# A change to a kernel

A Trainium2 kernel in raw Bass. Each change is traced through the code before it is run; then its result is given, and at the end why.

## The inputs

From the reference program:

~~~python
D_MODEL = 1024
BATCH = 1
SEQ = 128
DEPTH = 1
DEC_BATCH = 1
DEC_SEQ = 1024
PAST_LEN = 128
GRID_W = 64
CONV_WIDTH = D_MODEL // 2
MLSTM_HEADS = 4
MLSTM_DH = (D_MODEL // 2) // MLSTM_HEADS
MLSTM_W = MLSTM_HEADS * MLSTM_DH
MLSTM_CHUNK = 64
N_DIRS = 2
IN_COLS = 3 * CONV_WIDTH + 4 * MLSTM_W + 2 * N_DIRS * MLSTM_HEADS
PEER_HEADS = 8
PEER_DQ = 256
PEER_NKEYS = 128
PEER_N = PEER_NKEYS * PEER_NKEYS
PEER_TOPK = 16
PEER_BLOCK = 128
EPS = 1e-6
kernel_name = 'hymba_shortconv_bimlstm_peer_dit_step'
_drawn_inputs = setup_inputs
def setup_inputs(seed: int = 0) -> dict:
    key = jax.random.key(seed)
    ks = jax.random.split(key, 24)
    nrm = jax.random.normal
    D = D_MODEL
    f = jnp.float32
    return {
        'x_prompt': nrm(ks[0], (BATCH, SEQ, D), f),
        'x_sample': nrm(ks[1], (DEC_BATCH, DEC_SEQ, D), f),
        'state_C': 0.5 * nrm(ks[2], (DEC_BATCH, DEPTH, N_DIRS, MLSTM_HEADS, MLSTM_DH, MLSTM_DH), f),
        'state_n': 0.5 * nrm(ks[3], (DEC_BATCH, DEPTH, N_DIRS, MLSTM_HEADS, MLSTM_DH), f),
        'state_m': nrm(ks[4], (DEC_BATCH, DEPTH, N_DIRS, MLSTM_HEADS), f),
        'c': nrm(ks[5], (DEC_BATCH, D), f),
        'c_ctx': nrm(ks[6], (D,), f),
        'w_ada': 0.5 * D ** -0.5 * nrm(ks[7], (DEPTH, D, 6 * D), f),
        'b_ada': 0.01 * nrm(ks[8], (DEPTH, 6 * D), f),
        'g_norm1': 1.0 + 0.01 * nrm(ks[9], (DEPTH, D), f),
        'w_in': D ** -0.5 * nrm(ks[10], (DEPTH, D, IN_COLS), f),
        'b_igate': 0.1 * nrm(ks[11], (DEPTH, N_DIRS, MLSTM_HEADS), f),
        'b_fgate': 3.0 + 0.1 * nrm(ks[12], (DEPTH, N_DIRS, MLSTM_HEADS), f),
        'conv_w': 3.0 ** -0.5 * nrm(ks[13], (DEPTH, 3, CONV_WIDTH), f),
        'conv_b': 0.01 * nrm(ks[14], (DEPTH, CONV_WIDTH), f),
        'g_mlstm': 1.0 + 0.01 * nrm(ks[15], (DEPTH, MLSTM_HEADS, MLSTM_DH), f),
        'w_out': D ** -0.5 * nrm(ks[16], (DEPTH, D, D), f),
        'g_norm2': 1.0 + 0.01 * nrm(ks[17], (DEPTH, D), f),
        'peer_wq': D ** -0.5 * nrm(ks[18], (DEPTH, D, PEER_HEADS * PEER_DQ), f),
        'peer_k1': (PEER_DQ // 2) ** -0.5 * nrm(ks[19], (DEPTH, PEER_NKEYS, PEER_DQ // 2), f),
        'peer_k2': (PEER_DQ // 2) ** -0.5 * nrm(ks[20], (DEPTH, PEER_NKEYS, PEER_DQ // 2), f),
        'peer_u': D ** -0.5 * nrm(ks[21], (DEPTH, PEER_N, D), f),
        'peer_v': 0.3 * nrm(ks[22], (DEPTH, PEER_N, D), f),
        'g_final': 1.0 + 0.01 * nrm(ks[23], (D,), f),
    }
def setup_inputs(seed=0):
    import zlib
    import numpy as np
    out = dict(_drawn_inputs(seed))
    spreads = {}
    factors = {'state_C': 33.956,
     'state_n': 51.495,
     'state_m': 22.08,
     'g_norm1': 2.841,
     'conv_b': 44.738,
     'g_mlstm': 64.0,
     'g_norm2': 60.64,
     'g_final': 32.042}
    for name, (base, spread) in spreads.items():
        noise = np.random.default_rng([zlib.crc32(name.encode()), seed]).standard_normal(out[name].shape)
        drawn = base * np.exp(spread * noise) if base else spread * noise
        out[name] = __import__('jax').numpy.asarray(drawn.astype(out[name].dtype))
    for name, factor in factors.items():
        out[name] = (out[name] * factor).astype(out[name].dtype)
    return out
~~~

## The kernel

This version passes the check below. Parts that the changes do not touch are left out, as marked.

~~~python
from contextlib import ExitStack
import concourse.bass as bass
from concourse import mybir
ALU = mybir.AluOpType
ACT = mybir.ActivationFunctionType
F32 = mybir.dt.float32
U32 = mybir.dt.uint32
X = mybir.AxisListType.X
P = 128
D = 1024
KC = D // P
NT = 9
TOK = NT * P
BANK = 512
HEADS = 4
# ... lines 16 to 26 left out
def carry_wait(nc, t, engine):
    spot = t["carry"]
    if engine == "act":
        nc.scalar.copy(spot[:, 0:1], t["ident"][:, 0:1])
# ... lines 31 to 34 left out
def modulation_stage(nc, ctx, t, ident, hT, room, gates, g_in, started):
# ... lines 36 to 40 left out
    with ExitStack() as own:
        def sb(name, shape):
            return own.enter_context(nc.sbuf_tensor(name, shape, F32))
        def psum(name, shape):
            return own.enter_context(nc.psum_tensor(name, shape, F32))
        def sem(name):
            return ctx.enter_context(nc.semaphore(name))
# ... lines 48 to 50 left out
        xt, square, st = sb("xt", [P, NT, D]), sb("square", [P, D]), sb("st", [P, NT, 4])
        g1, gain, shift = sb("g1", [P, KC]), sb("gain", [P, KC, 2]), sb("shift", [P, KC, 2])
        diag = sb("rstd_diag", [P, NT, P])
# ... lines 54 to 57 left out
        x_in = t["x_in"] = [sem(f"x_in{i}") for i in range(NT)]
# ... lines 59 to 67 left out
        with nc.Block() as block:
            @block.sync
            def _(sp):
# ... lines 71 to 88 left out
                for i in range(2, NT):
# ... lines 90 to 100 left out
            def _(pool):
# ... lines 102 to 104 left out
                nc.gpsimd.affine_select(out=ident[:], in_=ident[:], compare_op=ALU.is_equal, fill=0.0,
                                        base=0, pattern=[[-1, P]], channel_multiplier=1).then_inc(started, 1)
            @block.scalar
            def _(act):
# ... lines 109 to 113 left out
                def evict_low(i):
                    act.wait_ge(turned, i + 1)
                    c = condition(i)
                    for k in range(HALF):
                        last = nc.scalar.activation(place(i, k), ps[i % FULL][:, k], ACT.Identity,
                                                    bias=shift[:, k, c:c + 1], scale=gain[:, k, c:c + 1])
# ... lines 120 to 123 left out
                for i in range(NT):
                    evict_low(i)
                    if i + 3 < NT:
                        root(i + 3)
            @block.tensor
            def _(pe):
# ... lines 130 to 160 left out
                for i in range(FULL, NT):
                    turn(i)
                    multiply(i + FIRST - FULL)
                for j in range(NT + FIRST - FULL, PIECES):
                    multiply(j)
            @block.vector
            def _(dve):
                def bias(j):
# ... lines 169 to 171 left out
                def scale(i):
                    dve.wait_ge(x_in[i], 16)
                    nc.vector.tensor_tensor_reduce(out=square[:], in0=xt[:, i], in1=xt[:, i], scale=1.0,
# ... lines 175 to 194 left out
                bias(0)
                bias(1)
                scale(0)
                scale(1)
                bias(2)
                bias(3)
                scale(2)
# ... lines 202 to 207 left out
                for j in range(2):
                    ks = slice(4 * j, 4 * j + 4)
                    column = ps_col[:, 2 + j, :].rearrange("p (q r) -> p q r", r=32)[:, :, 0:2]
                    nc.vector.scalar_tensor_tensor(out=gain[:, ks], in0=column, scalar=1.0,
                                                   in1=g1[:, ks].unsqueeze(2).to_broadcast([P, 4, 2]),
# ... lines 213 to 215 left out
                for i in range(NT):
                    evict_high(i)
                    if i + 3 < NT:
                        scale(i + 3)
                    if i:
                        bias(i + 3)
def mod_vector(t, cond, v):
    return t["mod"][cond, v * D:(v + 1) * D].partition_broadcast(P)
def context_stage(nc, ctx, t, ident, hT, gates, s, room):
    W = DH + 1
    HD = HEADS * DH
    NL = NT - 1
# ... lines 228 to 230 left out
    neg_u, decay, cols, masks, select = s["neg_u"], s["decay"], s["cols"], s["masks"], s["select"]
    conv, gm = s["conv"], s["gm"]
    h2 = s["ch2"]
    with ExitStack() as own:
        def sb(name, shape, dt=F32):
            return own.enter_context(nc.sbuf_tensor(name, shape, dt))
        def psum(name, shape):
            return own.enter_context(nc.psum_tensor(name, shape, F32))
        def sem(name):
            return ctx.enter_context(nc.semaphore(name))
# ... lines 241 to 249 left out
        chunks = lambda a: a.rearrange("h (c n) -> h c n", c=NT)
        cp = room[:, 11 * TOK:11 * TOK + KINDS * HD].rearrange("p (i h n) -> p i h n", i=KINDS, h=HEADS)
        ktok, sT, hsum = (sb(n, [P, HEADS, P])[:] for n in ("ctx_ktok", "ctx_sT", "ctx_hsum"))
        vtok = sb("ctx_vtok", [P, HEADS, W])[:]
        seen = vT[:].rearrange("p (d h n) -> p d h n", d=2, h=HEADS)
        kw = kT[:].rearrange("p (d h n) -> p d h n", d=2, h=HEADS)
# ... lines 256 to 258 left out
        ends, newm = sb("ends", [HEADS, 3, NT]), sb("newm", [HEADS, 2])
# ... lines 260 to 273 left out
        ps_cols = four[:, 3]
# ... lines 275 to 284 left out
        g_exp, g_turned, cols_ready, gp_taken = sem("g_exp"), sem("g_turned"), sem("cols_ready"), sem("gp_taken")
        consts, small_in, wo_in, vec_in = sem("c_consts"), sem("c_small_in"), sem("c_wo_in"), sem("c_vec_in")
        sides_done, sides_taken = sem("c_sides_done"), sem("c_sides_taken")
        spread, argued, exped = sem("c_spread"), sem("c_argued"), sem("c_exped")
        weighted, ready = sem("c_weighted"), sem("c_ready")
# ... lines 290 to 300 left out
        with nc.Block() as block:
# ... lines 302 to 337 left out
            def _(pool):
                nc.gpsimd.memset(select[:], 1.0)
                nc.gpsimd.memset(vtok[:, :, DH:W], 1.0)
                nc.gpsimd.memset(masks[:], 1.0)
                nc.gpsimd.iota(iota[:], pattern=[[1, TOPK]], base=0, channel_multiplier=0,
                               allow_small_or_imprecise_dtypes=True)
                pool.drain()
                nc.gpsimd.affine_select(out=masks[:, 0], in_=masks[:, 0], compare_op=ALU.is_ge, fill=0.0,
                                        base=0, pattern=[[1, P]], channel_multiplier=-1)
                nc.gpsimd.affine_select(out=masks[:, 1], in_=masks[:, 1], compare_op=ALU.is_ge, fill=0.0,
                                        base=0, pattern=[[-1, P]], channel_multiplier=1)
                nc.gpsimd.affine_select(out=select[:], in_=select[:], compare_op=ALU.is_equal, fill=0.0,
                                        base=0, pattern=[[-1, HEADS], [0, P]], channel_multiplier=1)
# ... lines 351 to 353 left out
            def _(pe):
# ... lines 355 to 387 left out
                def outer(d):
                    pe.wait_ge(weighted, d + 1)
                    if d:
                        pe.wait_ge(kv_taken, d)
                    for h in range(HEADS):
                        last = nc.tensor.matmul(wide(2)[:, h // 2, h % 2], kw[:, d, h], vtok[:, h], start=True,
                                                stop=True)
                    last.then_inc(kv_done, 1)
                def numerators(d):
                    pe.wait_ge(ready, d + 1)
                    pe.wait_ge(num_taken, d + 1)
                    for h in range(HEADS):
                        last = nc.tensor.matmul(wide(0)[:, h // 2, h % 2], seen[:, d, h], vtok[:, h], start=True,
# ... lines 401 to 405 left out
                for d in range(2):
                    for kind, src in enumerate((gmb, em)):
                        for c in range(NT):
                            at = ((d * 2 + kind) * NT + c) * HEADS
                            last = nc.tensor.transpose(ps_cols[:, at:at + HEADS], src[d][:, c * P:(c + 1) * P],
# ... lines 411 to 419 left out
                pe.wait_ge(cols_ready, 1)
# ... lines 421 to 473 left out
            def _(act):
                def gate_exps(d):
                    act.wait_ge(g_args, d + 1)
                    nc.scalar.activation(decay[:, d], decay[:, d], ACT.Exp)
                    nc.scalar.activation(em[d], em[d], ACT.Exp).then_inc(g_exp, 1)
                def take_head(n):
# ... lines 480 to 482 left out
                    nc.scalar.copy(cp[:, 0:3, h, :], src[:, 0:3])
                    nc.scalar.activation(cp[:, Q, h, :], src[:, Q], ACT.Copy, scale=float(DH) ** -0.5)
                    nc.scalar.copy(cp[:, K:OG + 1, h, :], src[:, K:OG + 1]).then_inc(head_taken, 1)
                act.wait_ge(g_forget, 1)
                for func, scale, bias in ((ACT.Abs, 1.0, 0.0), (ACT.Exp, -1.0, 0.0), (ACT.Ln, 1.0, 1.0)):
                    for d in range(2):
                        nc.scalar.activation(lg[d], gf[d] if func == ACT.Abs else lg[d], func, scale=scale, bias=bias)
                    act.drain()
                nc.scalar.copy(t["carry"][:, 0:1], ident[:, 0:1]).then_inc(g_log, 1)
                take_head(0)
                take_head(1)
                gate_exps(0)
                gate_exps(1)
                take_head(2)
                take_head(3)
                for b, out in ((0, ktok), (1, vtok[:, :, 0:DH]), (2, sT)):
                    act.wait_ge(sides_done, b + 1)
                    nc.scalar.copy(out, heads(b)).then_inc(sides_taken, 1)
# ... lines 501 to 508 stand in the diff
                act.drain()
                nc.scalar.activation(cp[:, OG], cp[:, OG], ACT.Sigmoid)
                for d in range(2):
                    act.wait_ge(kv_done, d + 1)
                    nc.scalar.copy(pairs(new[:, d]), wide(2)).then_inc(kv_taken, 1)
                act.wait_ge(h_meansq, 1)
                nc.scalar.activation(den[:, 1, :], den[:, 0, :], ACT.Sqrt).then_inc(h_rooted, 1)
                act.wait_ge(meansq, 1)
                nc.scalar.activation(st[:, 2:3], st[:, 1:2], ACT.Sqrt).then_inc(rooted, 1)
                act.wait_ge(turned, 1)
                nc.scalar.copy(h2T[:], four[:, 2:4].rearrange("p b (k n) -> p (b k) n", n=P)).then_inc(h2T_ready, 1)
                def take_query(h):
                    act.wait_ge(q_done, h + 1)
                    if h >= 2:
                        act.wait_ge(s_done, h - 1)
                    nc.scalar.copy(qs[:, h % 2], four[:, h % 2, 0:2 * P].rearrange("p (s n) -> p s n", s=2))\
                        .then_inc(q_copied, 1)
                def take_scores(h):
# ... lines 527 to 529 left out
                    nc.scalar.copy(sc[:], four[:, 2 + h % 2, 0:2 * P].rearrange("p (s n) -> p s n", s=2))\
                        .then_inc(s_copied, 1)
                def soften(h):
                    act.wait_ge(chosen, h + 1)
                    nc.scalar.activation(ex[:, h], best[:], ACT.Exp, bias=neg_best[:],
                                         accum_out=z[:, h:h + 1]).then_inc(softened, 1)
                take_query(0)
                for h in range(PH):
# ... lines 538 to 540 left out
                    if h == 4:
                        act.wait_ge(first_done, 2)
                        nc.scalar.copy(vT[:], pp[1][:]).then_inc(first_taken, 1)
                    if h == 6:
                        act.wait_ge(first_done, 3)
                        nc.scalar.copy(kT[:], pp[0][:]).then_inc(first_taken, 1)
# ... lines 547 to 550 left out
            def _(dve):
# ... lines 552 to 567 left out
                for d in range(2):
                    nc.vector.scalar_tensor_tensor(out=gf[d], in0=gf[d], scalar=0.0, in1=lg[d], op0=ALU.min,
                                                   op1=ALU.subtract)
                dve.drain()
                for d in range(2):
                    run = (lambda a: a) if d == 0 else (lambda a: a[:, ::-1])
                    end = P - 1 if d == 0 else 0
# ... lines 575 to 577 left out
                    nc.vector.tensor_tensor(gmb[d], gi[d], bsum, ALU.subtract)
# ... lines 579 to 583 left out
                    nc.vector.tensor_copy(ends[:, 0], chunks(top)[:, :, end])
                    nc.vector.tensor_copy(ends[:, 1], chunks(bsum)[:, :, end])
                    first = 1 if d == 0 else NT - 1
# ... lines 587 to 590 left out
                    src = slice(1, NT - 1) if d == 0 else slice(NT - 1, 1, -1)
                    dst = slice(2, NT) if d == 0 else slice(NT - 2, 0, -1)
# ... lines 593 to 595 left out
                    before = ends[:, 2, :].unsqueeze(2).to_broadcast([HEADS, NT, P])
# ... lines 597 to 599 left out
                    nc.vector.tensor_tensor(chunks(decay[:, d]), before, chunks(top), ALU.subtract)
                    dve.drain()
                    nc.vector.tensor_tensor(em[d], neg_u[:, d], bsum, ALU.subtract).then_inc(g_args, 1)
# ... lines 603 to 606 left out
                wide_tap = lambda j, n: tap(j).to_broadcast([P, HEADS, n])
                u, y = cp[:, XG], cp[:, CG]
                nc.vector.tensor_tensor(u, cp[:, CG], cp[:, XG], ALU.mult)
                dve.drain()
                nc.vector.tensor_tensor(y, u, wide_tap(1, P), ALU.mult)
                dve.drain()
                nc.vector.tensor_tensor(y, y, wide_tap(3, P), ALU.add)
                for j, to, frm in ((0, slice(1, None), slice(0, -1)), (2, slice(0, -1), slice(1, None))):
                    nc.vector.tensor_tensor(tmp[:, :, 0:P - 1], u[:, :, frm], wide_tap(j, P - 1), ALU.mult)
                    dve.drain()
                    nc.vector.tensor_tensor(y[:, :, to], y[:, :, to], tmp[:, :, 0:P - 1], ALU.add)
                    dve.drain()
                nc.vector.tensor_tensor(cat[:, 0:HEADS], cp[:, BG], y, ALU.mult)
                dve.wait_ge(consts, 1)
                dve.wait_ge(cols_ready, 1)
                for d in range(2):
# ... lines 623 to 629 stand in the diff
                dve.wait_ge(sides_taken, 3)
                for d in range(2):
                    end = P - 1 if d == 0 else 0
                    dve.wait_ge(exped, d + 1)
                    nc.vector.tensor_tensor(kw[:, d], ktok, seen[:, d, :, end:end + 1].to_broadcast([P, HEADS, P]),
                                            ALU.mult).then_inc(weighted, 1)
                    dve.drain()
                    nc.vector.tensor_tensor(seen[:, d], seen[:, d],
                                            masks[:, d, :].unsqueeze(1).to_broadcast([P, HEADS, P]), ALU.mult)
                    dve.drain()
                    nc.vector.tensor_tensor(seen[:, d], seen[:, d], sT, ALU.mult).then_inc(ready, 1)
                for d in range(2):
                    dve.wait_ge(num_done, d + 1)
                    two = lambda a: a.rearrange("p (b h) -> p b h", b=2)
                    tail = wide(0)[:, :, :, DH]
# ... lines 645 to 649 left out
                    nc.vector.tensor_tensor(den[:, 0, :], den[:, 0, :], cols[:, d, 1, 0, :], ALU.max)
# ... lines 651 to 653 left out
                    r = two(den[:, 1, :]).unsqueeze(3).to_broadcast([P, 2, 2, P])
# ... lines 655 to 668 left out
                nc.vector.tensor_tensor(hsum, hsum, den[:, 0, :].unsqueeze(2).to_broadcast([P, HEADS, P]), ALU.mult)\
                    .then_inc(h_ready, 1)
                dve.wait_ge(h_turned, 1)
                nc.vector.tensor_tensor(tmp[:], heads(2), gm[:].unsqueeze(2).to_broadcast([P, HEADS, P]), ALU.mult)
# ... lines 673 to 683 left out
                nc.vector.tensor_tensor_reduce(out=h2[:], in0=x1, in1=x1, scale=1.0, scalar=0.0,
# ... lines 685 to 694 left out
                for h in range(PH):
# ... lines 696 to 712 left out
                    nc.vector.tensor_tensor(cand.rearrange("p (a b) -> p a b", a=TOPK),
                                            val[:, 0, :].unsqueeze(2).to_broadcast([P, TOPK, TOPK]),
                                            val[:, 1, :].unsqueeze(1).to_broadcast([P, TOPK, TOPK]), ALU.add)
# ... lines 716 to 733 left out
                    nc.vector.tensor_tensor(onehot, iota[:].unsqueeze(1).to_broadcast([P, 2 * TOPK, TOPK]),
                                            flat.unsqueeze(2).to_broadcast([P, 2 * TOPK, TOPK]), ALU.is_equal)
                    dve.drain()
                    by_side = onehot.rearrange("p (s k) j -> p s k j", s=2)
                    nc.vector.tensor_tensor(by_side, by_side,
                                            ind[:].unsqueeze(2).to_broadcast([P, 2, TOPK, TOPK]), ALU.mult)
# ... lines 740 to 750 left out
BODY = ["ktok", "og", "vtok", "s", "u0", "a0", "cg", "kv0", "xg", "num0", "u1", "a1", "k", "kv1", "bg",
        "num1", "q", "v", "hT"]
NJ = len(BODY)
PROJ = {"cg": CG, "xg": XG, "bg": BG, "q": Q, "k": K, "v": V, "og": OG}
def region_of(name):
    return BODY.index(name) % 2
def left_out(h, name, region=None):
    if h < HEADS - 1:
        return 0
    return sum(BODY.index(x) < BODY.index(name) and region in (None, region_of(x)) for x in HANDED_ON)
def job_done(h, name):
    return h * NJ + (BODY.index(name) + 1 - left_out(h, name))
def region_free(h, name):
    r, j = region_of(name), BODY.index(name)
    before = sum(region_of(x) == r for x in BODY[:j])
    return r, h * sum(region_of(x) == r for x in BODY) + (1 + before - left_out(h, name, r))
def evicted(h, name):
    r, value = region_free(h, name)
    return r, value + 1
# ... lines 770 to 776 stand in the diff
            return own.enter_context(nc.sbuf_tensor(name, shape, F32))
        def sem(name):
            return ctx.enter_context(nc.semaphore(name))
        w, qT, kT, vT = s["w"], s["qT"], s["kT"], s["vT"]
        neg_u, decay, cols, masks, select = s["neg_u"], s["decay"], s["cols"], s["masks"], s["select"]
        conv, gm, ring = s["conv"], s["gm"], cx["ring"]
        by_tile = lambda a: a.rearrange("p (c n) -> p c n", c=NL)
# ... lines 784 to 789 stand in the diff
        y = sb("y", [P, NL * P])
        dec = sb("dec", [P, NL])
        den = sb("den", [P, 2, NL])
        mixed = sb("mixed_rows", [P, 2, NL * P])
        dot, gelu, wt, rz = sb("c_dot", [P, PH * TOPK]), sb("c_gelu", [P, PH * TOPK]), cx["wt"], sb("c_rz", [P, PH])
        acc = cx["acc"]
        region = [own.enter_context(nc.psum_tensor(f"region{r}", [P, 3 * BANK], F32)) for r in range(2)]
        w_in = s["w_in"]
        RS = cx["slots"]
        PICKS = PH * TOPK
        V_PICKS = sum(map(sum, BESIDE)) - PICKS
# ... lines 801 to 807 stand in the diff
        combined = sem("combined")
        mixed_out = [sem("conv_out"), sem("mlstm_out")]
        def wait_evicted(eng, h, name):
            r, value = evicted(h, name)
            eng.wait_ge(free[r], value)
        def reg(name):
            return region[region_of(name)]
        def toks(name):
            return reg(name)[:, 0:NL * P]
        def tiles(name):
            return reg(name)[:, 0:NL * P].rearrange("p (c n) -> p c n", c=NL)
        def wide(name):
            return reg(name)[:].rearrange("p (b n) -> p b n", b=3)[:, :, 0:3 * W].rearrange(
                "p b (c n) -> p b c n", c=3)
        def wide_at(name, c):
            return reg(name)[:, (c // 3) * BANK + (c % 3) * W:(c // 3) * BANK + (c % 3 + 1) * W]
        with nc.Block() as block:
            @block.sync
            def _(sp):
                def load_w(h, name):
                    sp.dma_start(w[:, PROJ[name]], t["w_in"][h, PROJ[name]]).then_inc(w_in[PROJ[name]], 16)
                def store_mixed(h, g, name):
                    wait_evicted(sp, h, name)
                    sp.dma_start(t["cat"][:, :, g * HEADS + h, :].rearrange("n p c -> p n c"),
                                 mixed[:, g].rearrange("p (n c) -> p n c", n=NL)).then_inc(mixed_out[g], 16)
# ... lines 833 to 835 left out
                for h in range(HEADS):
                    for name in BODY:
                        to = h + (2 if name in HANDED_ON else 1)
                        if name in PROJ and to < HEADS and not (name in HANDED_ON and h == HEADS - 1):
                            sp.wait_ge(jobs_done, job_done(h, name))
# ... lines 841 to 843 left out
                        if name == "num0":
                            sp.wait_ge(jobs_done, job_done(h, "num0"))
                            sp.dma_start(states[:, NL - 1], t["state"][1, h]).then_inc(state_in[1], 16)
                        elif name == "num1" and h < HEADS - 1:
                            sp.wait_ge(jobs_done, job_done(h, "num1"))
                            sp.dma_start(states[:, 0], t["state"][0, h + 1]).then_inc(state_in[0], 16)
                        elif name == "bg" and h == HEADS - 1:
                            sp.wait_ge(jobs_done, job_done(h, "bg"))
                            for a in range(2):
                                sp.dma_start(wo[:, :, a * BANK:(a + 1) * BANK],
                                             t["w_out"][:, :, a * BANK:(a + 1) * BANK]).then_inc(wo_in[a], 16)
                            sp.dma_start(gfin, t["g_final"].partition_broadcast(P)).then_inc(wo_in[1], 16)
                for d in range(2):
                    sp.wait_ge(mixed_out[d], 16 + 16 * HEADS)
            @block.gpsimd
            def _(pool):
                for r in range(2):
                    nc.gpsimd.memset(t["junk"][:, r:r + 1], 1.0).then_inc(free[r], 1)
                nc.gpsimd.memset(vtok[:, :, DH:W], 1.0)
# ... lines 863 to 869 stand in the diff
                    nc.gpsimd.indirect_dma_start(
                        out=ring[:, k % RS, :], out_offset=None, in_=t["uv_rows"],
                        in_offset=bass.IndirectOffsetOnAxis(ap=s["cexpert"][:, side, pick:pick + 1], axis=0),
                    ).then_inc(c_rows_in[k % RS], 16)
            @block.tensor
            def _(pe):
                def project(name, head, free_at):
                    pe.wait_ge(w_in[PROJ[name]], 16 * (HEADS + head))
                    pe.wait_ge(free[free_at[0]], free_at[1])
                    for k in range(KC):
                        for a, b in ((0, BANK), (BANK, NL * P)):
                            last = nc.tensor.matmul(reg(name)[:, a:b], w[:, PROJ[name], k, :], hT[:, k, P + a:P + b],
                                                    start=(k == 0), stop=(k == KC - 1))
                    last.then_inc(jobs_done, 1)
                def body(h):
                    def take(name):
                        r, value = region_free(h, name)
                        pe.wait_ge(free[r], value)
# ... lines 888 to 892 left out
                    def turn(name, src):
                        for c in range(NL):
                            last = nc.tensor.transpose(tiles(name)[:, c], src[:, c * P:(c + 1) * P], ident[:])
                        last.then_inc(jobs_done, 1)
                    take("ktok")
                    turn("ktok", kT)
# ... lines 899 to 902 left out
                    for c in range(NL):
                        last = nc.tensor.matmul(tiles("s")[:, c], kT[:, c * P:(c + 1) * P], qT[:, c * P:(c + 1) * P],
                                                start=True, stop=True)
                    last.then_inc(jobs_done, 1)
                    def spread_rows(d):
                        for src, name in ((neg_u, f"u{d}"), (decay, f"a{d}")):
# ... lines 909 to 912 left out
                            last.then_inc(jobs_done, 1)
                    def outer(d):
                        pe.wait_ge(weighted, h * 2 + (d + 1))
                        take(f"kv{d}")
                        for c in range(NL):
                            last = nc.tensor.matmul(wide_at(f"kv{d}", c), kw[:, c, :], vtok[:, c, :],
                                                    start=True, stop=True)
                        last.then_inc(jobs_done, 1)
                    def numerators(d):
                        pe.wait_ge(ready, h * 2 + (d + 1))
# ... lines 923 to 925 left out
                        for c in range(NL):
                            last = nc.tensor.matmul(wide_at(f"num{d}", c), seen[:, c, :], vtok[:, c, :],
# ... lines 928 to 930 left out
                        last.then_inc(jobs_done, 1)
                    spread_rows(0)
                    project_own("cg")
                    outer(0)
                    project_own("xg")
                    numerators(0)
                    spread_rows(1)
                    project_next("k")
                    outer(1)
                    project_own("bg")
                    numerators(1)
                    project_next("q")
                    project_next("v")
                    pe.wait_ge(h_ready, h + 1)
                    take("hT")
                    for c in range(NL):
                        last = nc.tensor.transpose(tiles("hT")[:, c], hsum[:, c, :], ident[:])
                    last.then_inc(jobs_done, 1)
# ... lines 949 to 954 stand in the diff
            def _(act):
                EVICT = {"q": (qT, float(DH) ** -0.5), "k": (kT, 1.0), "v": (vT, 1.0)}
                def body(h):
                    def evict(name, out, src, func=ACT.Copy, scale=1.0):
                        act.wait_ge(jobs_done, job_done(h, name))
                        nc.scalar.activation(out, src, func, scale=scale).then_inc(free[region_of(name)], 1)
                    def evict_next(name):
# ... lines 962 to 974 stand in the diff
                        out = num if d else hsum
                        for c in range(NL):
                            last = nc.scalar.activation(out[:, c, :], wide_at(f"num{d}", c)[:, 0:DH], ACT.Copy,
                                                        scale=den[:, 1, c:c + 1])
                        last.then_inc(free[region_of(f"num{d}")], 1)
                    def squares():
                        act.wait_ge(combined, h + 1)
                        for c in range(NL):
# ... lines 983 to 990 stand in the diff
                    exps(1)
                    evict_next("k")
                    divide(1)
                    squares()
                    act.wait_ge(meansq, h + 1)
                    nc.scalar.activation(den[:, 1, :], den[:, 0, :], ACT.Sqrt).then_inc(rooted, 1)
                    evict_next("q")
                    evict_next("v")
                def context_gelu():
                    act.wait_ge(c_read, PICKS)
                    nc.scalar.activation(gelu[:], dot[:], ACT.Gelu).then_inc(c_gelued, 1)
                for h in range(HEADS):
                    body(h)
            @block.vector
            def _(dve):
# ... lines 1006 to 1008 left out
                def context(until):
                    for k in range(done[0], until):
                        if k == PICKS:
# ... lines 1012 to 1014 left out
                            dve.drain()
                            by_head = wt.rearrange("p (h k) -> p h k", h=PH)
                            nc.vector.tensor_tensor(by_head, by_head,
                                                    rz[:].unsqueeze(2).to_broadcast([P, PH, TOPK]), ALU.mult)
                            dve.drain()
                        dve.wait_ge(c_rows_in[k % RS], 16 * (k // RS + 1))
                        row = ring[:, k % RS, :]
                        if k < PICKS:
                            nc.vector.tensor_tensor_reduce(out=row, in0=row, in1=s["ch2"][:], scale=1.0, scalar=0.0,
                                                           op0=ALU.mult, op1=ALU.add,
                                                           accum_out=dot[:, k:k + 1]).then_inc(c_read, 1)
                        else:
                            nc.vector.scalar_tensor_tensor(out=acc[:], in0=row, scalar=wt[:, k - PICKS:k - PICKS + 1],
                                                           in1=acc[:], op0=ALU.mult, op1=ALU.add).then_inc(c_read, 1)
                            dve.drain()
                    done[0] = max(done[0], until)
# ... lines 1031 to 1056 stand in the diff
                        order = list(range(NL - 1)) if d == 0 else list(range(NL - 1, 0, -1))
                        for c in order:
                            last = nc.vector.scalar_tensor_tensor(out=states[:, c + 1 if d == 0 else c - 1],
                                                           in0=states[:, c], scalar=dec[:, c:c + 1],
                                                           in1=wide_at(f"kv{d}", c), op0=ALU.mult, op1=ALU.add)
                            if c == order[-1]:
                                last.then_inc(free[region_of(f"kv{d}")], 1)
                            dve.drain()
                    def combine(d):
                        dve.wait_ge(jobs_done, job_done(h, f"num{d}"))
                        tail = wide(f"num{d}")[:, :, :, DH]
                        nc.vector.tensor_copy(den[:, 1, 0:6].rearrange("p (b c) -> p b c", b=2), tail[:, 0:2])
                        nc.vector.tensor_copy(den[:, 1, 6:NL], tail[:, 2, 0:2])
                        dve.drain()
                        nc.vector.scalar_tensor_tensor(out=den[:, 0, :], in0=den[:, 1, :], scalar=-1.0,
                                                       in1=den[:, 1, :], op0=ALU.mult, op1=ALU.max)
                        dve.drain()
                        nc.vector.tensor_tensor(den[:, 0, :], den[:, 0, :], cols[:, d, 1, 1:, h], ALU.max)
                        dve.drain()
# ... lines 1076 to 1082 stand in the diff
                    beside(h, 2)
                    dve.wait_ge(jobs_done, job_done(h, "xg"))
# ... lines 1085 to 1091 stand in the diff
                    for tap, (to, frm) in ((0, (slice(1, None), slice(0, -1))), (2, (slice(0, -1), slice(1, None)))):
                        yr = y[:].rearrange("p (r n) -> p r n", n=GRID)
                        ur = u.rearrange("p (r n) -> p r n", n=GRID)
                        nc.vector.scalar_tensor_tensor(out=yr[:, :, to], in0=ur[:, :, frm],
                                                       scalar=conv[:, h, tap:tap + 1], in1=yr[:, :, to],
                                                       op0=ALU.mult, op1=ALU.add)
                        dve.drain()
                    beside(h, 3)
                    chain(1)
                    beside(h, 4)
                    dve.wait_ge(jobs_done, job_done(h, "bg"))
                    dve.wait_ge(mixed_out[0], h * 16 + 16)
                    nc.vector.tensor_tensor(mixed[:, 0], toks("bg"), y[:], ALU.mult)\
                        .then_inc(free[region_of("bg")], 1)
                    combine(1)
                    wait_evicted(dve, h, "num0")
                    wait_evicted(dve, h, "num1")
                    nc.vector.tensor_tensor(hsum, hsum, num[:], ALU.add).then_inc(combined, 1)
                    dve.wait_ge(squared, h + 1)
# ... lines 1111 to 1115 left out
                    nc.vector.tensor_tensor(hsum, hsum, den[:, 0, :].unsqueeze(2).to_broadcast([P, NL, P]),
                                            ALU.mult).then_inc(h_ready, 1)
                    beside(h, 5)
                    dve.wait_ge(jobs_done, job_done(h, "hT"))
                    dve.wait_ge(mixed_out[1], h * 16 + 16)
                    nc.vector.scalar_tensor_tensor(out=mixed[:, 1], in0=toks("hT"), scalar=gm[:, h:h + 1],
                                                   in1=og, op0=ALU.mult, op1=ALU.mult)\
                        .then_inc(free[region_of("hT")], 1)
                for h in range(HEADS):
                    body(h)
def peer_stage(nc, ctx, t, ident, room, cx, wo, gfin, wo_in):
    NL = NT - 1
# ... lines 1128 to 1138 left out
    with ExitStack() as own:
        def sb(name, shape, dt=F32):
            return own.enter_context(nc.sbuf_tensor(name, shape, dt))
        def psum(name, shape):
            return own.enter_context(nc.psum_tensor(name, shape, F32))
        def sem(name):
            return ctx.enter_context(nc.semaphore(name))
# ... lines 1146 to 1192 left out
        with nc.Block() as block:
# ... lines 1194 to 1219 left out
            def _(pool):
                nc.gpsimd.iota(iota[:], pattern=[[1, TOPK]], base=0, channel_multiplier=0,
# ... lines 1222 to 1248 left out
            def _(pe):
# ... lines 1250 to 1292 left out
                with pe.Fori(0, NL) as i:
                    for h in range(PH):
# ... lines 1295 to 1297 left out
                        for k in range(UNIT):
# ... lines 1299 to 1309 left out
                            if h in MIX_UNITS and k == (MIX_AFTER + 1) * GROUP - 1:
                                mix_quarter(i + 1, MIX_UNITS.index(h))
# ... lines 1312 to 1314 left out
            def _(act):
                def query(i, h):
# ... lines 1317 to 1319 left out
                    nc.scalar.copy(qs[:], ps_q[:]).then_inc(q_copied, 1)
                def scores(i, h):
                    act.wait_ge(s_done, i * PH + (h + 1))
                    nc.scalar.copy(sc[:], ps_s[:]).then_inc(s_copied, 1)
                def soften(i, h):
                    act.wait_ge(chosen, i * PH + (h + 1))
                    nc.scalar.activation(ex[:, h % 2], best[:], ACT.Exp, bias=low[:],
# ... lines 1327 to 1330 left out
                def evict_h2T(n):
                    act.wait_ge(turned, n + 1)
                    nc.scalar.copy(h2T[:], ps_t[:].rearrange("p (k n) -> p k n", k=KC)).then_inc(h2T_ready, 1)
# ... lines 1334 to 1340 left out
                with act.Fori(0, NL) as i:
                    for h in range(PH):
                        for g in range(GROUPS):
# ... lines 1344 to 1347 left out
                            for k in range(g * GROUP, (g + 1) * GROUP):
                                act.wait_ge(summed, i * U_T + (h * UNIT + k + 1 + RING - DIAG))
                                nc.scalar.activation(diag[:, k % DIAG, :], ident[:], ACT.Copy,
                                                     scale=wt[:, h % 2, k:k + 1]).then_inc(diagonal, 1)
# ... lines 1352 to 1364 left out
            def _(dve):
# ... lines 1366 to 1381 left out
                def choose_sums(i, h):
                    dve.drain()
                    nc.vector.tensor_tensor(cand.rearrange("p (a b) -> p a b", a=TOPK),
                                            val[:, 0, :].unsqueeze(2).to_broadcast([P, TOPK, TOPK]),
                                            val[:, 1, :].unsqueeze(1).to_broadcast([P, TOPK, TOPK]), ALU.add)
# ... lines 1387 to 1399 left out
                def choose_experts(i, h):
# ... lines 1401 to 1405 left out
                    nc.vector.tensor_tensor(onehot, iota[:].unsqueeze(1).to_broadcast([P, 2 * TOPK, TOPK]),
                                            flat.unsqueeze(2).to_broadcast([P, 2 * TOPK, TOPK]), ALU.is_equal)
                    dve.drain()
                    by_side = onehot.rearrange("p (s k) j -> p s k j", s=2)
                    nc.vector.tensor_tensor(by_side, by_side,
                                            ind[:].unsqueeze(2).to_broadcast([P, 2, TOPK, TOPK]), ALU.mult)
# ... lines 1412 to 1426 left out
                def residual(n, gate1):
# ... lines 1428 to 1433 left out
                    nc.vector.tensor_tensor_reduce(out=next_h[:], in0=next_x[:], in1=next_x[:], scale=1.0, scalar=0.0,
# ... lines 1435 to 1453 left out
                def context_end():
# ... lines 1455 to 1459 left out
                    nc.vector.tensor_tensor_reduce(out=c_gate2, in0=c_x1, in1=c_x1, scale=1.0, scalar=0.0,
# ... lines 1461 to 1485 left out
                with dve.Fori(0, NL) as i:
                    nc.vector.tensor_copy(h2[:], next_h[:])
                    dve.drain()
                    for h in range(PH):
                        for g in range(GROUPS):
                            for k in range(g * GROUP, (g + 1) * GROUP):
                                dve.wait_ge(rows_in[k % RING], i * (16 * PH * UNIT // RING)
                                            + 16 * (h * (UNIT // RING) + k // RING + 1))
                                last = nc.vector.tensor_tensor_reduce(
                                    out=uv[:, k % RING, 0:D], in0=uv[:, k % RING, 0:D], in1=h2[:], scale=1.0,
# ... lines 1496 to 1498 left out
                            if g in CHOOSE_AFTER:
                                CHOICE[CHOOSE_AFTER.index(g)](i, h + 1)
# ... lines 1501 to 1512 left out
                    nc.vector.tensor_tensor_reduce(out=h2[:], in0=x1[:], in1=x1[:], scale=1.0, scalar=0.0,
# ... lines 1514 to 1522 left out
def build(nc, t):
    with ExitStack() as ctx:
        def sb(name, shape):
            return ctx.enter_context(nc.sbuf_tensor(name, shape, F32))
# ... lines 1527 to 1535 left out
        NL = NT - 1
        t["g_in"] = ctx.enter_context(nc.semaphore("g_in"))
        with ExitStack() as early:
# ... lines 1539 to 1547 left out
            with ExitStack() as both:
# ... lines 1549 to 1552 left out
                for name, shape in (("w", [P, KINDS, KC, P]), ("qT", [P, NL * P]), ("kT", [P, NL * P]),
                                    ("vT", [P, NL * P]), ("neg_u", [HEADS, 2, TOK]), ("decay", [HEADS, 2, TOK]),
                                    ("cols", [P, 2, 2, NT, HEADS]), ("masks", [P, 2, P]), ("select", [HEADS, HEADS, P]),
# ... lines 1556 to 1563 left out
def layouts(i):
# ... lines 1565 to 1571 left out
    out = {
        "x": np.concatenate([a["x_prompt"].reshape(1, P, D), a["x_sample"].reshape(NT - 1, P, D)]),
# ... lines 1574 to 1590 left out
OUTS = {"y": (NT, P, D), "new_C": (2, HEADS, DH, DH), "new_n": (2, HEADS, DH, 1), "new_m": (HEADS, 2)}
SCRATCH = {"mod": (2, 6 * D), "cat": (NT - 1, P, 2 * HEADS, P), "x1c": (P, D)}
def kernel(**inputs):
# ... lines 1594 to 1604 left out
    return (y[0].reshape(1, P, D), y[1:].reshape(1, (NT - 1) * P, D),
            r["out_new_C"].reshape(1, 1, 2, HEADS, DH, DH), r["out_new_n"].reshape(1, 1, 2, HEADS, DH),
            r["out_new_m"].T.reshape(1, 1, 2, HEADS))
~~~

## The check

Each version is built for the chip and then run in the instruction-level simulator with its race detector on. The run must end, and the outputs must be finite and agree with the reference within bounds. A version can fail by a data race, a semaphore race, a deadlock, NaN or inf, wrong values, a read of memory that it has not written, or a refusal by the build. The simulator fills memory that was never written with NaN and refuses most reads of bytes that still belong to an earlier tile.

## Change 1, to the kernel above

~~~diff
--- before.py
+++ after.py
@@ -501,8 +501,10 @@
                 act.wait_ge(first_done, 1)
                 nc.scalar.activation(qT[:], pp[0][:], ACT.Copy, scale=float(DH) ** -0.5).then_inc(first_taken, 1)
                 act.wait_ge(g_turned, 1)
-                nc.scalar.copy(cols[:].rearrange("p a b c h -> p (a b c h)"), ps_cols[:, 0:16 * NT])\
-                    .then_inc(cols_ready, 1)
+                by_kind = ps_cols[:, 0:16 * NT].rearrange("p (a b n) -> p a b n", a=2, b=2)
+                flat_cols = cols[:].rearrange("p a b c h -> p a b (c h)")
+                nc.scalar.activation(flat_cols[:, :, 0], by_kind[:, :, 0], ACT.Copy, scale=-1.0)
+                nc.scalar.copy(flat_cols[:, :, 1], by_kind[:, :, 1]).then_inc(cols_ready, 1)
                 for d in range(2):
                     act.wait_ge(argued, d + 1)
                     nc.scalar.activation(seen[:, d], seen[:, d], ACT.Exp).then_inc(exped, 1)
@@ -623,7 +625,7 @@
                     dve.wait_ge(spread, d + 1)
                     for h in range(HEADS):
                         last = nc.vector.tensor_scalar(seen[:, d, h], heads(d)[:, h], cols[:, d, 0, 0, h:h + 1], 0.0,
-                                                       ALU.add, ALU.min)
+                                                       ALU.subtract, ALU.min)
                     last.then_inc(argued, 1)
                 dve.drain()
                 nc.vector.memset(t["tock"][:, 0:1], 0.0).then_inc(num_taken, 1)
@@ -770,7 +772,8 @@
 def mixer_stage(nc, ctx, t, ident, hT, s, cx, wo, gfin, wo_in):
     W = DH + 1
     NL = NT - 1
-    BESIDE = ((17, 10, 7, 6, 9, 15), (17, 10, 7, 6, 9, 15), (16, 9, 7, 6, 9, 14), (17, 10, 7))
+    BESIDE = ((17, 11, 8, 7, 10, 13), (17, 11, 8, 7, 10, 9), (17, 11, 8, 7, 10, 13), (17, 11, 8))
+    MASK_AFTER = 12
     GELU_HEAD = 2
     with ExitStack() as own:
         def sb(name, shape):
@@ -784,6 +787,7 @@
         og, u = cx["spare"][0], cx["spare"][1]
         ktok, sT, qa, kw, hsum = (by_tile(a) for a in cx["spare"][2:7])
         vtok = sb("vtok", [P, NL, W])
+        sT_back = sb("sT_back", [P, NL, P])
         seen = sb("seen", [P, NL, P])
         states = sb("states", [P, NL, W])
         num = sb("num", [P, NL, P])
@@ -801,7 +805,7 @@
         cx["v_done"] = V_PICKS
         c_rows_in, c_read, c_gelued = cx["rows_in"], cx["read"], sem("c_gelued")
         jobs_done, free = sem("jobs_done"), [sem("region_free0"), sem("region_free1")]
-        exped, den_ready, squared = sem("exped"), sem("den_ready"), sem("h_squared")
+        masked, den_ready, squared = sem("masked"), sem("den_ready"), sem("h_squared")
         weighted, ready = sem("k_weighted"), sem("seen_ready")
         h_ready, rooted = sem("h_ready"), sem("h_rooted")
         meansq, state_in = sem("h_meansq"), [sem("state_in0"), sem("state_in1")]
@@ -863,7 +867,15 @@
                 pool.drain()
                 for d in range(2):
                     nc.gpsimd.memset(t["junk"][:, 2 + d:3 + d], 1.0).then_inc(mixed_out[d], 16)
+                starts = [sum(map(sum, BESIDE[:h])) for h in range(HEADS)]
                 for k in range(PICKS + V_PICKS):
+                    if k - MASK_AFTER in starts:
+                        wait_evicted(pool, starts.index(k - MASK_AFTER), "s")
+                        nc.gpsimd.affine_select(out=sT_back[:], in_=sT, compare_op=ALU.is_ge, fill=0.0, base=0,
+                                                pattern=[[0, NL], [-1, P]], channel_multiplier=1)
+                        pool.drain()
+                        nc.gpsimd.affine_select(out=sT, in_=sT, compare_op=ALU.is_ge, fill=0.0, base=0,
+                                                pattern=[[0, NL], [1, P]], channel_multiplier=-1).then_inc(masked, 1)
                     if k >= RS:
                         pool.wait_ge(c_read, k - RS + 1)
                     side, pick = divmod(k, PICKS)
@@ -949,6 +961,7 @@
                     if h < HEADS - 1:
                         for name in HANDED_ON:
                             wait_evicted(pe, h, name)
+                pe.wait_ge(mixed_out[0], 16)
                 for h in range(HEADS):
                     body(h)
             @block.scalar
@@ -962,13 +975,26 @@
                         if h < HEADS - 1:
                             out, scale = EVICT[name]
                             evict(name, out[:], toks(name), scale=scale)
+                    if h == GELU_HEAD:
+                        context_gelu()
                     evict("ktok", ktok, tiles("ktok"))
                     evict("og", og, toks("og"), func=ACT.Sigmoid)
                     evict("vtok", vtok[:, :, 0:DH], tiles("vtok"))
                     evict("s", sT, tiles("s"))
                     def exps(d):
-                        wait_evicted(act, h, f"u{d}")
-                        nc.scalar.activation(seen[:], seen[:], ACT.Exp).then_inc(exped, 1)
+                        act.wait_ge(jobs_done, job_done(h, f"u{d}"))
+                        for c in range(NL):
+                            last = nc.scalar.activation(seen[:, c, :], tiles(f"u{d}")[:, c], ACT.Relu, scale=-1.0,
+                                                        bias=cols[:, d, 0, c + 1, h:h + 1])
+                        last.then_inc(free[region_of(f"u{d}")], 1)
+                        act.drain()
+                        nc.scalar.activation(seen[:], seen[:], ACT.Exp, scale=-1.0)
+                        act.drain()
+                        end = P - 1 if d == 0 else 0
+                        for c in range(NL):
+                            last = nc.scalar.activation(kw[:, c, :], ktok[:, c, :], ACT.Copy,
+                                                        scale=seen[:, c, end:end + 1])
+                        last.then_inc(weighted, 1)
                         evict(f"a{d}", qa, tiles(f"a{d}"))
                     def divide(d):
                         act.wait_ge(den_ready, h * 2 + (d + 1))
@@ -983,8 +1009,6 @@
                             last = nc.scalar.activation(kw[:, c, :], hsum[:, c, :], ACT.Square,
                                                         accum_out=den[:, 1, c:c + 1])
                         last.then_inc(squared, 1)
-                    if h == GELU_HEAD:
-                        context_gelu()
                     exps(0)
                     evict("cg", u, toks("cg"))
                     divide(0)
@@ -1031,26 +1055,16 @@
                 def beside(h, place):
                     context(sum(map(sum, BESIDE[:h])) + sum(BESIDE[h][:place + 1]))
                 def body(h):
-                    def arguments(d):
-                        dve.wait_ge(jobs_done, job_done(h, f"u{d}"))
-                        for c in range(NL):
-                            last = nc.vector.tensor_scalar(seen[:, c, :], tiles(f"u{d}")[:, c],
-                                                           cols[:, d, 0, c + 1, h:h + 1], 0.0, ALU.add, ALU.min)
-                        last.then_inc(free[region_of(f"u{d}")], 1)
                     def weights(d):
                         end = P - 1 if d == 0 else 0
-                        dve.wait_ge(exped, h * 2 + (d + 1))
-                        wait_evicted(dve, h, "ktok")
+                        if d == 0:
+                            dve.wait_ge(masked, h + 1)
+                        dve.wait_ge(weighted, h * 2 + (d + 1))
                         wait_evicted(dve, h, f"a{d}")
                         nc.vector.tensor_copy(dec[:], qa[:, :, end])
-                        nc.vector.tensor_tensor(kw, ktok, seen[:, :, end:end + 1].to_broadcast([P, NL, P]),
-                                                ALU.mult).then_inc(weighted, 1)
                         dve.drain()
                         nc.vector.tensor_tensor(qa, qa, by_tile(qT[:]), ALU.mult)
-                        nc.vector.tensor_tensor(seen[:], seen[:],
-                                                masks[:, d, :].unsqueeze(1).to_broadcast([P, NL, P]), ALU.mult)
-                        dve.drain()
-                        nc.vector.tensor_tensor(seen[:], seen[:], sT, ALU.mult).then_inc(ready, 1)
+                        nc.vector.tensor_tensor(seen[:], seen[:], sT_back[:] if d else sT, ALU.mult).then_inc(ready, 1)
                     def chain(d):
                         dve.wait_ge(state_in[d], h * 16 + 16)
                         dve.wait_ge(jobs_done, job_done(h, f"kv{d}"))
@@ -1076,7 +1090,6 @@
                         nc.vector.reciprocal(den[:, 1, :], den[:, 0, :]).then_inc(den_ready, 1)
                         dve.drain()
                     beside(h, 0)
-                    arguments(0)
                     weights(0)
                     beside(h, 1)
                     chain(0)
@@ -1085,7 +1098,6 @@
                     nc.vector.tensor_tensor(u, toks("xg"), u, ALU.mult)\
                         .then_inc(free[region_of("xg")], 1)
                     combine(0)
-                    arguments(1)
                     weights(1)
                     nc.vector.tensor_scalar(y[:], u, conv[:, h, 1:2], conv[:, h, 3:4], ALU.mult, ALU.add)
                     dve.drain()
~~~

### Trace

1. Hunks in order.
 - Context ACT: the one copy of `ps_cols` into `cols` becomes a negated copy of kind 0 and a plain copy of kind 1; `cols_ready` sits on the second.
 - Context DVE: `ALU.add` becomes `ALU.subtract`.
 - `BESIDE` is retuned; `MASK_AFTER = 12`.
 - New `sT_back` [P, 8, 128].
 - Semaphore `exped` becomes `masked`.
 - Pool: two `affine_select` per head, in the gather loop.
 - PE: `pe.wait_ge(mixed_out[0], 16)` before the heads.
 - ACT: gelu moves to the front of head 2; `exps` now evicts u, takes the exp and makes `kw`.
 - ACT: the old gelu call goes.
 - DVE: `arguments` goes; `weights` loses `kw` and the mask multiply.
 - DVE: both calls of `arguments` go.

2. Columns. The transposes write at `((d * 2 + kind) * NT + c) * HEADS`, so 16*9 = 144 columns are (2, 2, 36). `by_kind[:, :, 0]` is [P, 2, 36], as is `flat_cols[:, :, 0]`. Kind 0 is `gmb`, now stored as -gmb. Context: u - (-gmb), min 0, as before. Does any printed reader still expect +gmb? The denominators read `cols[:, d, 1, ...]`, kind 1; the remaining kind-0 reader is `exps`. The first ACT write carries no increment, but ScalarE is strict FIFO and the second copy carries it, the same form as the head loops that signal on `last`.

3. Mixer arithmetic. `ACT.Relu, scale=-1.0, bias=cols[...]` gives max(0, -u - gmb) = -min(u + gmb, 0). The Exp with scale -1 gives exp(min(u + gmb, 0)), the old value, at most 1. The bias is a [P, 1] SBUF operand, legal; the source is PSUM, legal for ScalarE. A drain stands between Relu and Exp, and between Exp and the use of `seen[:, c, end:end + 1]` as scale. `kw` takes unmasked `seen`, as the old code did.

4. Masks. Old `masks[:, 0]` keeps column - partition >= 0; the new in-place select has pattern `[[0, NL], [1, P]]`, multiplier -1: the same. `sT_back` has [-1, P], +1: `masks[:, 1]`. The backward copy is made from the unmasked `sT` first, then `pool.drain()`, then the in-place one. Both operands are SBUF, so Pool may touch them. Multiplying sT by its mask instead of `seen` leaves the product unchanged.

5. Can the Pool see sT half written? `wait_evicted(pool, h, "s")`: s is in region 1 after og, so the value is h*9 + 1 + 1 + 1 = 9h + 3. Region 1 next rises with a0, and PE takes a0 only once free[1] has 9h + 3. Different increments therefore cannot satisfy this wait early.

6. Reuse in the next head. ACT rewrites sT in head h+1 after finishing body h, which waited on `den_ready` 2h + 2 and `meansq`. DVE raises those after `weights(1)`, whose `weights(0)` had waited `masked >= h + 1`. Pool rewrites `sT_back` after that ACT eviction, so DVE's read in `weights(1)` is behind it.

7. Do the gathers and masks deadlock? Sums per head: 66, 62, 66, 36; starts 0, 66, 128, 194. Masks stand at k = 12, 78, 140, 206; there are 230 gathers, so 206 occurs. Head 0: DVE's `beside(0, 0)` needs picks 0..16, so the Pool must pass k = 12, which waits for s. ACT evicts s from PE's early jobs alone. Head 1: DVE still in head 0 needs picks up to 65, all issued before the stop at 78. Head 3: `beside(2, 5)` needs up to 193, the stop is 206. Before each `weights(0)` DVE has consumed 17 picks, more than 12, so ring waits ahead of the mask are met whatever RS is.

8. Gelu. 66 + 62 = 128 = PICKS, reached at `beside(1, 5)`. ACT then holds at head 2's start until `c_read` is 128; DVE gets there using only `h_ready` work of head 1, which ACT has already finished. Pool's stop at 140 waits for s of head 2, which follows gelu; no cycle. DVE's code at `k == PICKS` is partly left out. V_PICKS becomes 102, below 128, and is handed on through `cx["v_done"]`; the lines using it are left out.

9. Region order. PE: u0, a0, cg, kv0, xg, num0, u1, a1, k, kv1. ACT: u0, a0, cg, num0, u1, a1, k. Each needed eviction precedes: cg takes region 0 after u0, kv0 takes region 1 after a0, a1 after num0 from `divide(0)`, which follows DVE's `combine(0)`; DVE's `weights(1)` comes after that. No cycle. The counts of `free` are unchanged, since u's single increment only changes engine.

10. Overwrites of `seen` and `kw` by ACT. `exps(1)` waits for u1's job, later on PE than kv0 and num0, the readers of both. MATMULs complete in program order, as the Trainium skill's TensorE page states. Next head's u0 follows num1. `squares` uses `kw` after `den_ready` for num1, hence after kv1. DVE's in-place `seen` multiply waits `weighted`, raised by the last `kw` instruction, so ACT's column reads are over.

11. Lost waits. DVE's wait on ktok goes with its read of ktok. ACT now reads ktok, written by itself with drains between. The ones column of `vtok` is written by Pool and read by PE: the new `mixed_out[0] >= 16` follows Pool's `pool.drain()`. Could a store meet it? A store adds 16 only after bg is evicted, and DVE's bg waits for the first 16. Closed.

12. Removed drain in `weights`: the `qa` multiply is now followed directly by the `seen` multiply with `ready`. Does PE possibly read `qa` early? VectorE is strict FIFO and its DRAIN lets the next op start only when the pipe has emptied; the Trainium skill warns against dependent same-engine reads, but these two operations are independent of each other. `ready` on the later one covers the earlier. `dec` is copied from `qa` before a kept drain.

13. Space. `sT_back` adds 8*128*4 = 4096 bytes per partition. `cx["slots"]` and the other shapes are left out, so the total cannot be formed.

14. Weighing. Signs, masks, counts and waits agree. The riskiest access is Pool's in-place write of `sT` against DVE; `dve.wait_ge(masked, h + 1)` closes it, and `den_ready` closes the reuse. Remaining doubt is space and unseen users of V_PICKS. The forecast is a pass.

Verdict before the run: it passes the check (chance of passing: 80 in 100).

### Result

The version passed the check. It also gave the right result on a Trainium2 chip.

## Why change 1 passed

A near version failed with a data race:

~~~text
RaceCondition: Single-core race (core 0)
READ(vtok) without proper synchronization with prior op WRITE(vtok) which is Pool instruction #20, but this READ is only synchronized with Pool instructions through #19.
Prior Instruction I-2329 :  PL Memset out=[dt.float32@vtok_set+128:[[1032, 128], [129, 8]]] mode=Const constant=1065353216 
Current Instruction I-3336 :  PE Matmult wait:S[region_free1]>=4 out=[dt.float32@region1_set:[[1536, 128], [1, 129]]] in=[dt.float32@vtok_set:[[1032, 128], [1, 129]], dt.float32@room_set+11264:[[16384, 128], [1, 128]]] start_tensor_calc=True stop_tensor_calc=True tile_size=(128, 128) tile_position=(0, 0) 
~~~

From that version to this one:

~~~diff
--- before.py
+++ after.py
@@ -962,4 +962,5 @@
                         for name in HANDED_ON:
                             wait_evicted(pe, h, name)
+                pe.wait_ge(mixed_out[0], 16)
                 for h in range(HEADS):
                     body(h)
~~~

The change moves `weighted` from the VectorE to the ScalarE, and that takes away an ordering nobody wrote for its own sake. PE's `outer` reads `vtok`, whose ones column is set by Pool's `nc.gpsimd.memset(vtok[:, :, DH:W], 1.0)`.

In the kernel before the change `weighted` came from DVE after `beside(h, 0)`. There `dve.wait_ge(c_rows_in[k % RS], ...)` waits for a gather that Pool issues after that memset and `pool.drain()`. PE's wait on `weighted` therefore inherited the memset.

Now ACT raises `weighted` from u, `ktok` and `cols`, and head 0 on ACT holds no such wait before it. The near version lacks only `pe.wait_ge(mixed_out[0], 16)`. Its message names Pool's `Memset` on `vtok` (#20) and a PE matmul waiting `region_free1` >= 4, which is head 0's kv0: 1 + og, s, a0. PE is synchronized only through #19; likely that is the junk memset raising `free[1]`, just before #20.

The added wait is met by Pool's junk memset after `pool.drain()`. No store can meet it first, since DVE's bg needs those 16 before any store.

The deciding rule, that a read must be synchronized with another engine's write, comes from the message; the skill states that engines synchronize only through semaphores.

The trace in hindsight. Step 11 decided it: it names the `vtok` ones column, Pool as writer, PE as reader, and the new wait behind `pool.drain()`. Its list of lost waits omits the inherited path, `c_rows_in` through DVE to `weighted`, which is why the line became necessary.

Step 12, "lets the next op start only when the pipe has emptied": the skill page adds that a next op which is not held starts earlier. What remains for that step is strict FIFO and `ready` on the later multiply.

Recounted and right: 9h + 3; sums 66, 62, 66, 36; masks at 12, 78, 140, 206; 230 gathers; V_PICKS 102; 4096 bytes.

Steps 8 and 13 left users of V_PICKS and the space total open on left-out lines; the result settles both.

To carry over. When a semaphore's increment moves to another engine, list what the old incrementing engine had waited for before it, and check that every reader behind that semaphore still has a path to each such write, one-time memsets included.
